# A change to a kernel

A Trainium2 kernel in raw Bass for eight cores. Each change is traced through the code before it is run; then its result is given, and at the end why.

## The inputs

From the reference program:

~~~python
D_MODEL = 1024
BATCH = 1
SEQ = 1024
DEPTH = 1
CHUNK = 64
PLE_DIM = 256
RET_HEADS = 4
RET_QK_DIM = 64
RET_V_DIM = 128
RET_ROT_BASE = 10000.0
ATT_Q_HEADS = 8
ATT_KV_HEADS = 2
ATT_HEAD_DIM = 64
WINDOW = 128
WINDOW_CHUNKS = WINDOW // CHUNK
ROPE_THETA = 500000.0
ROPE_DIM = ATT_HEAD_DIM // 4
D_FF = 2816
CONV_WIDTH = 3
LN_EPS = 1e-5
RMS_EPS = 1e-6
NEG_INF = -1e30
ALPHA = (2.0 * DEPTH) ** 0.25
BETA = (8.0 * DEPTH) ** -0.25
RET_Q_W = RET_HEADS * RET_QK_DIM
RET_V_W = RET_HEADS * RET_V_DIM
ATT_Q_W = ATT_Q_HEADS * ATT_HEAD_DIM
ATT_KV_W = ATT_KV_HEADS * ATT_HEAD_DIM
IN_WIDTHS = (RET_Q_W, RET_Q_W, RET_V_W, RET_V_W, ATT_Q_W, ATT_KV_W, ATT_KV_W)
IN_SCALES = (1.0, 1.0, BETA, 1.0, 1.0, 1.0, BETA)
IN_SPLITS = tuple(int(s) for s in np.cumsum(IN_WIDTHS)[:-1])
IN_COLS = sum(IN_WIDTHS)
MIX_WIDTH = RET_V_W + ATT_Q_W
kernel_name = "hybrid_retention_swa_sink_layer"
_drawn_inputs = setup_inputs
def setup_inputs(seed: int = 0) -> dict:
    key = jax.random.key(seed)
    ks = jax.random.split(key, 16)
    def nrm(k, shape, scale):
        return jax.random.normal(k, shape, jnp.float32) * scale
    x = nrm(ks[0], (BATCH, SEQ, D_MODEL), 1.0)
    p = nrm(ks[1], (DEPTH, BATCH, SEQ, PLE_DIM), 1.0)
    positions = (jax.random.randint(ks[2], (BATCH, 1), 0, 4096, jnp.int32)
                 + jnp.arange(SEQ, dtype=jnp.int32)[None, :])
    col_scale = jnp.concatenate([jnp.full((w,), s, jnp.float32) for w, s in zip(IN_WIDTHS, IN_SCALES)])
    w_in = nrm(ks[3], (DEPTH, D_MODEL, IN_COLS), D_MODEL ** -0.5) * col_scale
    w_out = nrm(ks[4], (DEPTH, MIX_WIDTH, D_MODEL), MIX_WIDTH ** -0.5 * BETA)
    attn_sinks = nrm(ks[5], (DEPTH, ATT_Q_HEADS), 0.5)
    ln1_g = 1.0 + nrm(ks[6], (DEPTH, D_MODEL), 0.02)
    ln1_b = nrm(ks[7], (DEPTH, D_MODEL), 0.02)
    w_up = nrm(ks[8], (DEPTH, D_MODEL, 2 * D_FF), D_MODEL ** -0.5)
    conv_w = nrm(ks[9], (DEPTH, CONV_WIDTH, 2 * D_FF), CONV_WIDTH ** -0.5)
    conv_b = nrm(ks[10], (DEPTH, 2 * D_FF), 0.02)
    w_down = nrm(ks[11], (DEPTH, D_FF, D_MODEL), D_FF ** -0.5 * BETA)
    ln2_g = 1.0 + nrm(ks[12], (DEPTH, D_MODEL), 0.02)
    ln2_b = nrm(ks[13], (DEPTH, D_MODEL), 0.02)
    w_ple_gate = nrm(ks[14], (DEPTH, D_MODEL, D_MODEL), D_MODEL ** -0.5)
    w_ple_proj = nrm(ks[15], (DEPTH, PLE_DIM, D_MODEL), PLE_DIM ** -0.5)
    return {"x": x, "p": p, "positions": positions, "w_in": w_in, "w_out": w_out,
            "attn_sinks": attn_sinks, "ln1_g": ln1_g, "ln1_b": ln1_b, "w_up": w_up,
            "conv_w": conv_w, "conv_b": conv_b, "w_down": w_down, "ln2_g": ln2_g,
            "ln2_b": ln2_b, "w_ple_gate": w_ple_gate, "w_ple_proj": w_ple_proj}
def setup_inputs(seed=0):
    import zlib
    import numpy as np
    out = dict(_drawn_inputs(seed))
    spreads = {}
    factors = {'attn_sinks': 8.0,
     'ln1_g': 2.9,
     'ln1_b': 3.079,
     'conv_b': 7.234,
     'ln2_g': 3.214,
     'ln2_b': 3.055}
    for name, (base, spread) in spreads.items():
        noise = np.random.default_rng([zlib.crc32(name.encode()), seed]).standard_normal(out[name].shape)
        drawn = base * np.exp(spread * noise) if base else spread * noise
        out[name] = __import__('jax').numpy.asarray(drawn.astype(out[name].dtype))
    for name, factor in factors.items():
        out[name] = (out[name] * factor).astype(out[name].dtype)
    return out
~~~

## The kernel

This version passes the check below. Parts that the changes do not touch are left out, as marked.

~~~python
import itertools
import numpy as np
import concourse.bass as bass
from concourse import mybir
from contextlib import ExitStack
P = 128
CORES = 8
TOKENS = 1024
MODEL = 1024
NK = MODEL // P
CHUNK = 64
RET_HEADS, RET_QK, RET_V = 4, 64, 128
PAIRS = RET_HEADS // 2
Q_HEADS, KV_HEADS, HEAD = 8, 2, 64
GROUP = Q_HEADS // KV_HEADS
FF = 2816
NF = FF // P
ROPE_DIM = HEAD // 4
HALF_R, HALF_A = RET_QK // 2, ROPE_DIM // 2
ALPHA = 2.0 ** 0.25
LN_EPS, RMS_EPS = 1e-5, 1e-6
HALO = 2
QW = P + HALO
WIN = 2 * P
Q0 = WIN - QW
PRE_T = TOKENS // P - 2
W = 512
MASKED = -1e30
WARM_UP = 8
ANGLE_MAGIC = 1.5 * 2.0 ** 23
TWO_PI = (6.28125, 1.9340515136718750e-3, 1.2551362e-6)
PI_BELOW = 3.1415925
EXCHANGE = [(d + HALF_A) % ROPE_DIM if d < ROPE_DIM else d for d in range(32)]
A_FREQ_R, A_FREQ_A, A_FREQ_PRE = 0, 1, 2
A_END = A_FREQ_PRE + HALF_R
B_QDEC = 0
B_KDEC = B_QDEC + PAIRS * QW
B_KDEC_PRE = B_KDEC + RET_HEADS
B_SDEC = B_KDEC_PRE + PRE_T * RET_HEADS
B_IDENT = B_SDEC + PAIRS
B_DECAY = B_IDENT + P
B_DECAY_H = B_DECAY + RET_HEADS * P
B_END = B_DECAY_H + RET_HEADS * HALO
C_PREV_MASK, C_HALO_KEEP = 0, 1
S_SINK, S_SINK_H, S_LN1 = 2, 6, 8
S_END = S_LN1 + 2 * NK
UNIT = 2048
SLOTS = 14
PREVIOUS = ["xT0", "xT1", "xT2", "x0", "x1", "x2"]
OTHERS = ["xw", "rk_hi", "x0_hi", "x1_hi", "x2_hi", "kx"]
GATES = 4
UNITS = ["rk", "xw", "rk_hi", "akv", "rq", "aq0", "aq1", "rg0", "rg1", "rv0", "rv1", "xT0", "xT1", "xT2", "x0", "x0_hi",
         "x1", "x1_hi", "x2", "x2_hi", "kx", "out3", "out0", "out1", "out2"]
LEAD = ["rk", "akv"]
LEAD_CUTS = (0, 1, 2, 4, 6, NK)
SLOT = {"akv": 0, "rq": 1, "aq0": 2, "aq1": 3, "rg0": 4, "rg1": 5, "xT0": 6, "xT1": 7, "rk": 8, "rv0": 9, "rv1": 10,
        "rk_hi": 11, "xw": 12, "xT2": 13, "x0": 0, "x1": 1, "x2": 2, "x0_hi": 3, "x1_hi": 4, "x2_hi": 5, "kx": 6, "out3": 7,
        "out0": 8, "out1": 11, "out2": 13}
TURNS = [4, 5, 1, 2, 0, 6, 9, 10, 8, 11]
GATE_HI = [12, 7, 13, 3]
_ffn = [f"up{f}" for f in range(NF)]
for _j in reversed(range(NF // 2)):
    _ffn.insert(2 * _j + 2, f"down{_j}")
GATE_PARTS = 4
GATE_FROM = 4
for _j in range(GATES):
    _ffn.insert(_ffn.index(f"up{GATE_FROM + 1 + _j * GATE_PARTS}") + 1, f"gate{_j}")
_ring = list(TURNS)
for _u in _ffn:
    SLOT[_u] = _ring.pop(0)
    if not _u.startswith("gate"):
        _ring.append(SLOT[_u])
UNITS += _ffn
SHARED = [u for u in UNITS if u not in PREVIOUS + OTHERS + LEAD] + ["ple"]
def build(nc, lead, xw, x_units, w_units, cst_a_in, cst_q_in, cst_b_in, small_in, pos_in, conv_in, ln2, pT_in, out):
    fp32, f32r = mybir.dt.float32, mybir.dt.float32r
    ALU, ACT, AX = mybir.AluOpType, mybir.ActivationFunctionType, mybir.AxisListType
    ctx = ExitStack()
    with ctx:
        offsets = {}
        place = {"next": nc.sbuf_base + (-nc.sbuf_base) % 64}
        def sb(name, shape, dt=fp32):
            t = nc.alloc_sbuf_tensor_at(name, [P] + list(shape), dt, offset=place["next"])
            offsets[t.name] = place["next"]
            size = 4 * int(np.prod(shape))
            place["next"] += size + (-size) % 32
            assert place["next"] <= nc.sbuf_top, name
            return t
        def over(name, first, shape, dt=fp32):
            return nc.alloc_sbuf_tensor_at(name, [P] + list(shape), dt, offset=offsets[first.name])
        def sem(name):
            return ctx.enter_context(nc.semaphore(name))
        slots = [sb(f"slot{j}", [UNIT]) for j in range(SLOTS)]
        parts = [over(f"part{j}", slots[j], [UNIT], f32r) for j in range(SLOTS)]
        rk_hi, rk_lo = parts[SLOT["rk_hi"]][:, :], parts[SLOT["rk"]][:, :]
        xT = slots[SLOT["xw"]][:, :].rearrange("p (k t) -> p k t", k=NK)
        cst_a, cst_b = sb("cst_a", [A_END]), sb("cst_b", [B_END])
        small = sb("small", [S_END])
        conv = sb("conv", [NF, 8])
        ones_rms, ones_ln, alpha_ident = sb("ones_rms", [P]), sb("ones_ln", [P]), sb("alpha_ident", [P])
        spare = sb("spare", [1])
        minus_half, eps_rms, eps_ln = sb("minus_half", [1]), sb("eps_rms", [1]), sb("eps_ln", [1])
        res, res_sq = sb("res", [NK, QW]), sb("res_sq", [NK, QW])
        mixT, hT = sb("mixT", [NK, QW]), sb("hT", [NK, QW])
        rstd1, bias_h, halo = sb("rstd1", [QW]), sb("bias_h", [NK]), sb("halo", [NK, HALO])
        newton = sb("newton", [QW])
        pT = sb("pT", [2, P])
        ple_w = over("ple_w", res, [UNIT])
        assert offsets[res.name] + 4 * UNIT <= offsets[mixT.name]
        x_hi = [over("x_hi0", res, [UNIT], f32r), over("x_hi1", mixT, [UNIT], f32r)]
        first_half = place["next"]
        xT2_hi = sb("xT2_hi", [UNIT], f32r)
        tall_hi = {"xT0": x_hi[0][:, :], "xT1": x_hi[1][:, :], "xT2": xT2_hi[:, :]}
        flat_hi = {f"x{j}": parts[SLOT[f"x{j}_hi"]][:, :] for j in range(3)}
        N_TRIG = 2 * WIN + PRE_T * HALF_R
        posi, pos = sb("posi", [WIN + PRE_T], mybir.dt.int32), sb("pos", [WIN + PRE_T])
# ... lines 117 to 127 left out
        k_pre = sb("k_pre", [PRE_T, RET_HEADS * RET_QK])
        k_hi = over("k_hi", rk_raw, [PRE_T, RET_HEADS * RET_QK], f32r)
        assert offsets[rk_raw.name] + 4 * PRE_T * RET_HEADS * RET_QK <= offsets[rkT.name]
        k_lo = over("k_lo", k_pre, [PRE_T, RET_HEADS * RET_QK], f32r)
        w_sums, w_sum, x_sum = over("w_sums", rq_rot, [4, NK]), over("w_sum", sin, [NK]), over("x_sum", by_sin, [QW])
        kx = slots[SLOT["kx"]][:, :].rearrange("p (k c) -> p k c", k=NK)
        hg = over("hg", k_pre, [NK, QW + 1])
        state_p, state_o = sb("state_p", [PAIRS, RET_V]), sb("state_o", [PAIRS, RET_V])
# ... lines 136 to 156 left out
        sig, o = sb("sig", [MODEL]), sb("o", [MODEL])
        assert max(place["next"], place["end"]) <= nc.sbuf_top
        gate_hi = [parts[j][:, :] for j in GATE_HI]
        ident = cst_b[:, B_IDENT:B_DECAY]
# ... lines 161 to 172 left out
        banks = [ctx.enter_context(nc.psum_tensor(f"bank{j}", [P, W], fp32)) for j in range(8)]
        def bank(j):
            return banks[j][:, :]
        U_BANK, D_BANK, T_BANK, GATE_BANK = ((6, 7), (0, 2)), (3, 1), (6, 7, 1, 2), (0, 3, 6)
        OUT_BANK, GROUPS = (0, 7, 6), (slice(0, 3), slice(3, 6), slice(6, NK))
        Z_TILES = (slice(0, 2), slice(2, 5), slice(5, NK))
        Z_LAST = Z_TILES[-1]
        PIECES = (slice(0, W), slice(W, 2 * W - P), slice(2 * W - P, 2 * W))
        def before(u):
            return next((v for v in reversed(UNITS[:UNITS.index(u)]) if SLOT[v] == SLOT[u]), None)
        landed = {u: sum(SLOT[v] == SLOT[u] and v not in OTHERS + LEAD for v in UNITS[:n + 1])
                  for n, u in enumerate(UNITS)}
        def unit(u, shape, buffer=slots):
            t = buffer[SLOT[u]][:, :]
            return t.rearrange("p (a b) -> p a b", a=shape[0]) if len(shape) == 2 else \
                t.rearrange("p (a b c) -> p a b c", a=shape[0], b=shape[1])
        unit_in = [sem(f"unit_in{j}") for j in range(SLOTS)]
        lead_in = {u: [sem(f"{u}_in{j}") for j in range(len(LEAD_CUTS) - 1)] for u in ("rk", "xw", "akv")}
        cst_a_s, cst_q_s, cst_b_s, pos_s, small_s, conv_s, pT_s, gains_s = (
            sem(n) for n in ("cst_a", "cst_q", "cst_b", "pos", "small", "conv", "pT", "gains"))
        out_s = sem("out")
        filled, alpha_s = sem("filled"), sem("alpha")
        angle_s, sine_s = sem("angle"), sem("sine")
        proj_rk, proj_ak, proj_rq, proj_aq, proj_v, proj_rg = (
            sem("proj_" + n) for n in ("rk", "ak", "rq", "aq", "v", "rg"))
        raw_rk, raw_ak, raw_rq, raw_aq = (sem("raw_" + n) for n in ("rk", "ak", "rq", "aq"))
        swap_rk, swap_rq = sem("swap_rk"), sem("swap_rq")
        rot_rk, rot_ak, rot_rq, rot_aq = (sem("rot_" + n) for n in ("rk", "ak", "rq", "aq"))
        v_s, v_even_s, silu_s = sem("v"), sem("v_even"), sem("silu")
        rk_hi_s, rk_lo_s, xT_lo_s, x_lo_s, x_hi_s = (
            sem(n) for n in ("rk_hi", "rk_lo", "xT_lo", "x_lo", "x_hi"))
        pre_proj, pre_read, pre_rot, k_hi_s, k_lo_s = (sem(n) for n in ("pre_proj", "pre_read", "pre_rot", "k_hi", "k_lo"))
        kprev_T, kprev_s = sem("kprev_T"), sem("kprev")
        r_score, r_decayed = sem("r_score"), sem("r_decayed")
        a_score, a_max, a_rest, a_exp, a_prob, a_pT, a_pT_s, a_y, a_mix = (
            sem("a_" + n) for n in ("score", "max", "rest", "exp", "prob", "pT", "pT_s", "y", "mix"))
        kx_done, kx_s, own_done, own_s, st_done, st_s = (
            sem(n) for n in ("kx_done", "kx", "own_done", "own", "st_done", "st"))
        r_y, r_sq, r_ms, r_rstd, r_mix = (sem("r_" + n) for n in ("y", "sq", "ms", "rstd", "mix"))
        o_done, r_added = sem("o_done"), sem("r_added")
        l_weights, l_mean, l_x, l_sq, l_var, l_rstd, l_z, l_h, l_halo = (
            sem("l_" + n) for n in ("weights", "mean", "x", "sq", "var", "rstd", "z", "h", "halo"))
        u_done, c_init, c_a, c_done, gelu_s, g_mul, g_hi_s, g_lo_s, down_hi_s, down_lo_s, d_done, d_half = (
            sem(n) for n in ("u_done", "c_init", "c_a", "c_done", "gelu", "g_mul", "g_hi", "g_lo", "down_hi", "down_lo",
                             "d_done", "d_half"))
        ple_s, l_hg, l_h_last, u0_s = (sem(n) for n in ("ple", "l_hg", "l_h_last", "u0"))
        ple_done, centred_d, centred_a = sem("ple_done"), sem("centred_d"), sem("centred_a")
        n_var, n_rstd, n_cg, n_h, n_T, n_hi, n_lo = (
            sem("n_" + n) for n in ("var", "rstd", "cg", "h", "T", "hi", "lo"))
        gate_hi_s, gate_lo_s = sem("gate_hi"), sem("gate_lo")
        gt_done, sig_s, gt_add = (sem(n) for n in ("gt_done", "sig", "gt_add"))
        dve_s, act_s = sem("dve"), sem("act")
        FILLS = 7
        GATE_TASKS = GATES * GATE_PARTS
        QUARTER = MODEL // 4
        def gate_part(q):
            return q // GATE_PARTS, slice(q % GATE_PARTS * (UNIT // GATE_PARTS),
                                          (q % GATE_PARTS + 1) * (UNIT // GATE_PARTS))
        def wait_unit(engine, u):
            engine.wait_ge(unit_in[SLOT[u]], 16 * landed[u])
        def lead_tile(u, j):
            a, b = LEAD_CUTS[j:j + 2]
            return slots[SLOT[u]][:, a * WIN:b * WIN]
        def lead_part(u, j):
            a, b = LEAD_CUTS[j:j + 2]
            flat, at = (xw, 0) if u == "xw" else (lead, LEAD.index(u) * P * UNIT)
            return flat[at + a * P * WIN:at + b * P * WIN].rearrange("(p c) -> p c", p=P)
        def last_use(u):
            kind = u.rstrip("0123456789")
            j = int(u[len(kind):] or 0)
            return {"rk": (pre_proj, PRE_T), "rk_hi": (pre_proj, PRE_T), "xw": (l_x, 1),
                    "akv": (proj_v, 1), "rq": (proj_rq, 1), "aq": (proj_aq, j + 1), "rg": (proj_rg, j + 1),
                    "rv": (st_done, 1), "kx": (st_done, 1),
                    "xT": (pre_proj, 2 * j + 2),
                    "x": (kx_done, NK), "x0_hi": (kx_done, NK), "x1_hi": (kx_done, NK), "x2_hi": (kx_done, NK),
                    "out": (o_done, (1, 2, 2, 3)[j % 4]),
                    "up": (u_done, 2 * j + 2), "down": (down_lo_s, 2 * j + 2)}[kind]
        block = ctx.enter_context(nc.Block())
        @block.sync
        def _(sp):
            def load(u):
                if before(u):
                    sp.wait_ge(*last_use(before(u)))
                src = x_units[PREVIOUS.index(u)] if u in PREVIOUS else w_units[SHARED.index(u)]
                sp.dma_start(slots[SLOT[u]][:, :], src).then_inc(unit_in[SLOT[u]], 16)
            for j in range(len(LEAD_CUTS) - 1):
                sp.dma_start(lead_tile("rk", j), lead_part("rk", j)).then_inc(lead_in["rk"][j], 16)
                if j % 2:
                    sp.dma_start(lead_tile("akv", j), lead_part("akv", j)).then_inc(lead_in["akv"][j], 16)
                if j == 2:
                    sp.dma_start(posi[:, :], pos_in).then_inc(pos_s, 16)
                    sp.dma_start(cst_a[:, :], cst_a_in).then_inc(cst_a_s, 16)
            load("rq")
            sp.dma_start(cst_b[:, 0:B_IDENT], cst_q_in).then_inc(cst_q_s, 16)
            for u in ("aq0", "aq1", "rg0", "rg1"):
                load(u)
            sp.dma_start(small[:, :], small_in).then_inc(small_s, 16)
            sp.dma_start(cst_b[:, B_IDENT:B_END], cst_b_in).then_inc(cst_b_s, 16)
            for u in UNITS[UNITS.index("rv0"):UNITS.index("kx")]:
                if u not in OTHERS:
                    load(u)
            sp.dma_start(pT[:, :, :], pT_in).then_inc(pT_s, 16)
            sp.dma_start(conv[:, :, :], conv_in).then_inc(conv_s, 16)
            for u in UNITS[UNITS.index("out3"):]:
                if u == f"up{NF // 2}":
                    sp.wait_ge(o_done, 3)
                    sp.dma_start(gains[:, :, :], ln2).then_inc(gains_s, 16)
                load(u)
            sp.wait_ge(l_var, 1)
            sp.wait_ge(l_h, Z_LAST.start)
            sp.wait_ge(l_h_last, 1)
            sp.dma_start(ple_w[:, :], w_units[SHARED.index("ple")]).then_inc(ple_s, 16)
            for n, cols in enumerate(PIECES):
                sp.wait_ge(gt_add, n + 1)
                sp.dma_start(out[:, cols], o[:, cols]).then_inc(out_s, 16)
            sp.wait_ge(out_s, 16 * len(PIECES))
        @block.tensor
        def _(pe):
            mm = nc.tensor.matmul
            def three(dst, a_hi, a_lo, b_hi, b_lo, first, last):
                mm(dst, a_hi, b_hi, start=first, stop=False)
                mm(dst, a_hi, b_lo, start=False, stop=False)
                return mm(dst, a_lo, b_hi, start=False, stop=last)
            def columns(dst, w, x):
                for k in range(NK):
                    last = mm(dst, w(k), x(k), start=k == 0, stop=k == NK - 1)
                return last
            def tokens(dst, x, w):
                for k in range(NK):
                    last = mm(dst, x(k), w(k), start=k == 0, stop=k == NK - 1)
                return last
            def window(k):
                return xT[:, k, :]
            def queries(k):
                return xT[:, k, Q0:WIN]
            pe.wait_ge(filled, 1)
            for _ in range(WARM_UP):
                mm(bank(6)[:, 0:P], ones_rms[:, :], ones_rms[:, :], start=True, stop=True)
            rk_w, akv_w = unit("rk", (NK, 256)), unit("akv", (NK, 256))
            RK_BANK = (0, 7)
            def lead_piece(u, k):
                if k in LEAD_CUTS:
                    pe.wait_ge(lead_in[u][LEAD_CUTS.index(k)], 16)
            for k in range(NK):
                lead_piece("rk", k)
                lead_piece("xw", k)
                for n in range(PAIRS):
                    last = mm(bank(RK_BANK[n])[:, 0:WIN], rk_w[:, k, n * P:(n + 1) * P], window(k), start=k == 0,
                              stop=k == NK - 1)
                    if k == NK - 1:
                        last.then_inc(proj_rk, 1)
                lead_piece("akv", k)
                last = mm(bank(1)[:, 0:WIN], akv_w[:, k, 0:P], window(k), start=k == 0, stop=k == NK - 1)
                if k == NK - 1:
                    last.then_inc(proj_ak, 1)
                for b in range(2):
                    last = mm(bank(2)[:, b * P:(b + 1) * P], xT[:, k, b * P:(b + 1) * P], akv_w[:, k, P:2 * P],
                              start=k == 0 and b == 0, stop=k == NK - 1 and b == 1, skip_group_check=True)
            last.then_inc(proj_v, 1)
            def project(u, dst, done):
                wait_unit(pe, u)
                w = unit(u, (NK, 256))
                for n in range(2):
                    last = columns(dst[:, n * QW:(n + 1) * QW], lambda k: w[:, k, n * P:(n + 1) * P], queries)
                last.then_inc(done, 1)
            project("rq", bank(4), proj_rq)
            project("aq0", bank(6), proj_aq)
            pe.wait_ge(raw_rk, 2)
            project("aq1", bank(7), proj_aq)
            project("rg0", bank(5), proj_rg)
            pe.wait_ge(raw_aq, 1)
            project("rg1", bank(6), proj_rg)
            pe.wait_ge(raw_rq, 1)
            def att_scores():
                pe.wait_ge(rot_aq, 2)
                pe.wait_ge(v_s, 1)
                for e in range(2):
                    dst = bank(1 + e).rearrange("p (c g k) -> p c g k", c=2, g=KV_HEADS)
                    runs = [(0, P, CHUNK), (CHUNK, CHUNK, CHUNK)] if e == 0 else [(0, P, P)]
                    for cp in range(2):
                        for at, key, size in runs:
                            last = mm(dst[:, cp, :, at:at + size],
                                      aqT[:, e, 2 * cp:2 * cp + 2, :].rearrange("p c i -> p (c i)"),
                                      akT[:, :, key:key + size], start=True, stop=True)
                    last.then_inc(a_score, 1)
                mm(bank(0)[0:GROUP * HALO, 0:2 * P].rearrange("p (g k) -> p g k", g=KV_HEADS),
                   aqT_h[:, :, :].rearrange("p c i -> p (c i)"), akT[:, :, 0:P], start=True, stop=True)\
                    .then_inc(a_score, 1)
            rv_w = [unit(f"rv{p}", (NK, 256)) for p in range(PAIRS)]
            for b in range(2):
                if b:
# ... lines 364 to 372 left out
            def transpose(dst, src, rows=P):
                return nc.tensor.transpose(dst, src, ident[0:rows, 0:rows])
# ... lines 375 to 385 left out
            PRE_BANK = (7, 0)
            for t in range(PRE_T):
                if t == 0:
                    pe.wait_ge(raw_aq, 2)
                    pe.wait_ge(rk_lo_s, 1)
                elif t == 1:
                    pe.wait_ge(a_exp, 3)
# ... lines 393 to 455 left out
            def retention_out(h):
                return bank(1 + h // 2)[:, (h % 2) * QW:(h % 2 + 1) * QW]
            def values_of(block, h):
                return rv[:, block, h * RET_V:(h + 1) * RET_V]
# ... lines 460 to 475 left out
            OUT_TILES = [range(g.start, g.stop) for g in GROUPS]
            def out_part(n, heads, first, last):
                for k in heads:
                    for m in OUT_TILES[n]:
                        w = unit(f"out{m // 2}", (NK, 256))
                        i = m - OUT_TILES[n][0]
                        ins = mm(bank(OUT_BANK[n])[:, i * QW:(i + 1) * QW], w[:, k, (m % 2) * P:(m % 2 + 1) * P],
                                 mixT[:, k, :], start=first and k == heads[0] and i == 0,
                                 stop=last and k == heads[-1] and m == OUT_TILES[n][-1], skip_group_check=True)
                return ins
# ... lines 486 to 544 left out
                def high(half):
                    cols = slice(half * W, (half + 1) * W)
                    mm(bank(D_BANK[half]), g_hi[:, f % 4, :], down_hi[:, f % 3, cols], start=f == 0, stop=False)
                    mm(bank(D_BANK[half]), g_hi[:, f % 4, :], down_lo[:, f % 3, cols], start=False, stop=False)
                    if f == 0:
                        pe.wait_ge(alpha_s, 1)
                        for k in range(4 * half, 4 * half + 4):
                            mm(bank(D_BANK[half])[:, (k % 4) * P:(k % 4 + 1) * P], hT[:, k, HALO:QW],
                               alpha_ident[:, :], start=False, stop=False)
                def low(half):
                    cols = slice(half * W, (half + 1) * W)
                    if half == 0:
                        pe.wait_ge(g_lo_s, f + 1)
                    return mm(bank(D_BANK[half]), g_lo[:, f % 4, :], down_hi[:, f % 3, cols], start=False,
                              stop=f == NF - 1)
# ... lines 560 to 573 left out
            def embed(parts):
                for q, k in parts:
                    dst = bank(4 + q // 2)[:, q % 2 * QUARTER:(q % 2 + 1) * QUARTER]
                    last = mm(dst, pT[:, k, :], ple_rows[:, k, q * QUARTER:(q + 1) * QUARTER], start=k == 0, stop=k == 1)
                return last
            EMBED = [(q, k) for q in range(4) for k in range(2)]
# ... lines 580 to 587 left out
            def turn(q):
                pe.wait_ge(n_h, q + 1)
                for i in range(2):
                    last = transpose(bank(T_BANK[q])[:, i * P:(i + 1) * P],
                                     h2[:, q * QUARTER + i * P:q * QUARTER + (i + 1) * P])
                last.then_inc(n_T, 1)
            def gate_columns(k, piece):
                return slice((k % 2) * MODEL + piece.start, (k % 2) * MODEL + piece.stop)
            def gate_high_rows(n, k):
                dst = bank(GATE_BANK[n])[:, 0:PIECES[n].stop - PIECES[n].start]
                cols = gate_columns(k, PIECES[n])
                if n == 0 and k % 2 == 0:
                    pe.wait_ge(n_hi, k // 2 + 1)
                mm(dst, h2T_hi[:, k, :], gate_hi[k // 2][:, cols], start=k == 0, stop=False)
                mm(dst, h2T_hi[:, k, :], parts[SLOT[f"gate{k // 2}"]][:, cols], start=False, stop=False)
            def gate_low_rows(n, k):
                dst = bank(GATE_BANK[n])[:, 0:PIECES[n].stop - PIECES[n].start]
                if n == 0 and k % 4 == 0:
                    pe.wait_ge(n_lo, k // 4 + 1)
                return mm(dst, h2T_lo[:, k, :], gate_hi[k // 2][:, gate_columns(k, PIECES[n])], start=False,
                          stop=k == NK - 1)
# ... lines 609 to 622 left out
            last.then_inc(gt_done, 1)
            for n in range(1, len(PIECES)):
                for k in range(NK):
                    gate_high_rows(n, k)
# ... lines 627 to 629 left out
        @block.scalar
        def _(act):
            A = nc.scalar.activation
            steps = {"n": 0}
            def copy(dst, src):
                return A(dst, src, ACT.Copy)
            def split_hi(dst, u):
                act.wait_ge(unit_in[SLOT[u]], 16 * landed[u])
                return copy(dst, slots[SLOT[u]][:, :])
            for j in range(len(LEAD_CUTS) - 1):
                act.dma_start(lead_tile("xw", j), lead_part("xw", j)).then_inc(lead_in["xw"][j], 16)
                if j % 2 == 0:
                    act.dma_start(lead_tile("akv", j), lead_part("akv", j)).then_inc(lead_in["akv"][j], 16)
            act.wait_ge(filled, 1)
            copy(newton[:, 0:P], ones_rms[:, :])
            def swap(dst, src, done):
                for at in (0, RET_QK):
                    for a, b in ((at, at + HALF_R), (at + HALF_R, at)):
                        act.dma_start(dst[a:a + HALF_R, :], src[b:b + HALF_R, :]).then_inc(done, 16)
            for j in range(len(LEAD_CUTS) - 1):
                act.wait_ge(lead_in["rk"][j], 16)
            copy(rk_hi, slots[SLOT["rk"]][:, :]).then_inc(rk_hi_s, 1)
            for n in range(PAIRS):
                act.wait_ge(proj_rk, n + 1)
                copy(rk_raw[:, n, :], bank((0, 7)[n])[:, 0:WIN]).then_inc(raw_rk, 1)
            act.wait_ge(proj_ak, 1)
            copy(ak_raw[:, :], bank(1)[:, 0:WIN]).then_inc(raw_ak, 1)
            act.wait_ge(proj_v, 1)
            copy(av[:, :, :].rearrange("p b e -> p (b e)"), bank(2)[:, 0:256]).then_inc(v_s, 1)
            act.wait_ge(raw_rk, 2)
            swap(rk_sw, rk_raw[:, :, :].rearrange("p n t -> p (n t)"), swap_rk)
# ... lines 661 to 663 left out
            act.wait_ge(proj_rq, 1)
            copy(rq_raw[:, :, :].rearrange("p n t -> p (n t)"), bank(4)[:, 0:2 * QW]).then_inc(raw_rq, 1)
            for j in range(2):
                act.wait_ge(proj_aq, j + 1)
                copy(aq_raw[:, 2 * j:2 * j + 2, :].rearrange("p n t -> p (n t)"), bank(6 + j)[:, 0:2 * QW])\
                    .then_inc(raw_aq, 1)
                if j == 0:
# ... lines 671 to 673 left out
            def tall_split(j):
                split_hi(tall_hi[f"xT{j}"], f"xT{j}").then_inc(x_hi_s, 1)
            tall_split(0)
            def flat_split(j):
                act.wait_ge(*last_use(before(f"x{j}_hi")))
                split_hi(flat_hi[f"x{j}"], f"x{j}").then_inc(x_hi_s, 1)
            def exps(n, src, dst, rows, blocks):
                act.wait_ge(a_max, n + 1)
                act.wait_ge(a_rest, n // 2 + 1)
                for b in range(blocks):
                    A(dst[0:rows, b, :], src[0:rows, b * P:(b + 1) * P], ACT.Exp, bias=stat[0:rows, n, 1, b:b + 1],
                      scale=HEAD ** -0.5, accum_out=stat[0:rows, n, 2, b:b + 1])
                A(stat[0:rows, n, 4, 0:blocks], stat[0:rows, n, 3, 0:blocks], ACT.Exp).then_inc(a_exp, 1)
# ... lines 687 to 691 left out
            act.wait_ge(proj_v, 2)
            copy(rv[:, 0, :], bank(3)).then_inc(v_s, 1)
            for j in range(2):
                flat_split(j)
            act.wait_ge(proj_v, 3)
            copy(rv[:, 1, :], bank(4)).then_inc(v_s, 1)
            flat_split(2)
            for j in range(2):
# ... lines 700 to 702 left out
            for e in range(2):
                act.wait_ge(a_pT, e + 1)
                copy(probsT[:, e, :, :].rearrange("p b q -> p (b q)"), bank(1 + e)).then_inc(a_pT_s, 1)
            act.wait_ge(a_pT, 3)
            copy(probsT_h[:, :, :].rearrange("p g q -> p (g q)"), bank(3)[:, 0:16]).then_inc(a_pT_s, 1)
            for t in range(PRE_T):
                act.wait_ge(pre_rot, t + 1)
                copy(k_hi[:, t, :], k_pre[:, t, :]).then_inc(k_hi_s, 1)
            act.wait_ge(a_y, 1)
            for e in range(2):
                copy(mixT[:, 4:8, HALO + e * CHUNK:HALO + (e + 1) * CHUNK],
                     bank(4)[:, e * 256:(e + 1) * 256].rearrange("p (c i) -> p c i", c=GROUP))
            copy(mixT[:, 4:8, 0:HALO], bank(5)[:, 0:8].rearrange("p (c i) -> p c i", c=GROUP)).then_inc(a_mix, 1)
            def take_kx(k):
                act.wait_ge(kx_done, k + 1)
                copy(kx[:, k, :], bank((7, 0)[k % 2])[:, 0:256]).then_inc(kx_s, 1)
            for k in range(NK):
                take_kx(k)
# ... lines 721 to 737 left out
            def rsqrt(y, v, eps):
                A(y, v, ACT.Ln, bias=eps).then_inc(act_s, 1)
                steps["n"] += 1
                act.wait_ge(act_s, steps["n"])
                return A(y, y, ACT.Exp, scale=-0.5)
# ... lines 743 to 752 left out
            for m in range(Z_LAST.start):
                act.wait_ge(l_z, 1 if m < Z_TILES[0].stop else 2)
                A(hT[:, m, HALO:QW], res[:, m, HALO:QW], ACT.Identity, bias=ln1_b[:, m:m + 1]).then_inc(l_h, 1)
            act.wait_ge(conv_s, 16)
            def down_split(f):
                if f % 2 == 0:
                    wait_unit(act, f"down{f // 2}")
                if f >= 3:
                    act.wait_ge(d_done, f - 2)
                copy(down_hi[:, f % 3, :], unit(f"down{f // 2}", (2, MODEL))[:, f % 2, :]).then_inc(down_hi_s, 1)
            def conv_first(f, part):
                if f == 0:
                    act.wait_ge(u0_s, part + 1)
                act.wait_ge(u_done, 2 * f + part + 1)
                if f >= 2 and part == 0:
                    act.wait_ge(g_mul, f - 1)
                par = conv[:, f, part * 4:part * 4 + 4]
                u = bank(U_BANK[f % 2][part]) if f else u0[:, part, :]
                A(conv_ab[:, f % 2, part, :], u[:, HALO:QW], ACT.Identity,
                  scale=par[:, 2:3], bias=par[:, 3:4]).then_inc(c_init, 1)
            def gate_high(q):
                j, cols = gate_part(q)
                wait_unit(act, f"gate{j}")
                copy(gate_hi[j][:, cols], slots[SLOT[f"gate{j}"]][:, cols]).then_inc(gate_hi_s, 1)
            down_split(0)
            for f in range(NF):
# ... lines 779 to 794 left out
        def _(dve):
            V = nc.vector
            steps = {"n": 0}
            def own(ins):
                ins.then_inc(dve_s, 1)
                steps["n"] += 1
            def settle():
                dve.wait_ge(dve_s, steps["n"])
            def split_lo(dst, src, hi):
                return V.tensor_tensor(dst, src, hi.bitcast(fp32), ALU.subtract)
            def unit_lo(u, hi):
                return split_lo(parts[SLOT[u]][:, :], slots[SLOT[u]][:, :], hi)
            dve.wait_ge(pos_s, 16)
            dve.wait_ge(cst_a_s, 16)
# ... lines 809 to 828 left out
            for part in TWO_PI:
                for turns in (turns_hi, turns_lo):
                    own(V.scalar_tensor_tensor(out=ang, in0=turns, scalar=-part, in1=ang, op0=ALU.mult, op1=ALU.add))
                    settle()
            own(V.tensor_scalar(ang, ang, PI_BELOW, -PI_BELOW, ALU.min, ALU.max))
            settle()
            V.tensor_copy(cos[:, :], ang).then_inc(angle_s, 1)
            dve.wait_ge(rk_hi_s, 1)
            dve.wait_ge(proj_rk, 2)
            split_lo(rk_lo, slots[SLOT["rk"]][:, :], rk_hi).then_inc(rk_lo_s, 1)
            dve.wait_ge(sine_s, 2)
            own(V.tensor_tensor(cos[:, :], cos[:, :], cos[:, :], ALU.mult))
            settle()
            own(V.tensor_scalar(cos[:, :], cos[:, :], -2.0, 1.0, ALU.mult, ALU.add))
            settle()
            def rotate(raw, swapped, trig, toks, n, products_read=None):
                if products_read is not None:
                    dve.wait_ge(*products_read)
                width = toks.stop - toks.start
# ... lines 848 to 864 left out
            def tables(view, c):
                shape = [P, PRE_T, RET_HEADS, HALF_R]
                return V.tensor_tensor(view, c.unsqueeze(2).to_broadcast(shape),
                                       k_decay_pre.unsqueeze(3).to_broadcast(shape), ALU.mult)
            for j in range(2):
                dve.wait_ge(raw_aq, j + 1)
                a, b = rotate(aq_raw[:, 2 * j:2 * j + 2, :], None, trig_a, slice(Q0, WIN), 2,
                              (rot_aq, 1) if j else (rot_ak, 1))
                V.tensor_tensor(aqT_h[:, 2 * j:2 * j + 2, :], a[:, :, 0:HALO], b[:, :, 0:HALO], ALU.add)
                for e in range(2):
# ... lines 875 to 892 left out
            def tall_lo(j):
                dve.wait_ge(x_hi_s, j + 1)
                unit_lo(f"xT{j}", tall_hi[f"xT{j}"]).then_inc(xT_lo_s, 1)
            def flat_lo(j):
                dve.wait_ge(x_hi_s, PRE_T // 2 + j + 1)
                unit_lo(f"x{j}", flat_hi[f"x{j}"]).then_inc(x_lo_s, 1)
            def row_max(n, scores, rows, blocks):
                own(V.reduce_max(stat[0:rows, n, 0, 0:blocks], scores[0:rows, :].rearrange("p (b k) -> p b k", k=P),
                                 AX.X))
            def both(j):
                return stat[:, 0:2, j, :], stat[0:GROUP * HALO, 2, j, 0:KV_HEADS]
            def att_max():
                sinks = sink.unsqueeze(1).to_broadcast([P, 2, 4]), sink_h
                for top, snk in zip(both(0), sinks):
                    own(V.scalar_tensor_tensor(out=top, in0=top, scalar=HEAD ** -0.5, in1=snk, op0=ALU.mult,
                                               op1=ALU.max))
                settle()
                for neg, top, count in zip(both(1), both(0), (2, 1)):
                    V.tensor_scalar(neg, top, -1.0, None, ALU.mult).then_inc(a_max, count)
                for rest, snk, top in zip(both(3), sinks, both(0)):
                    V.tensor_tensor(rest, snk, top, ALU.subtract).then_inc(a_rest, 1)
            def att_normalise(n, dst, rows, blocks):
                dve.wait_ge(a_exp, n + 1)
                total = stat[0:rows, n, 5, 0:blocks]
                own(V.tensor_tensor(total, stat[0:rows, n, 2, 0:blocks], stat[0:rows, n, 4, 0:blocks], ALU.add))
                settle()
                own(V.reciprocal(total, total))
                settle()
                V.tensor_tensor(dst, dst, total.unsqueeze(2).to_broadcast([rows, blocks, P]), ALU.mult)\
                    .then_inc(a_prob, 1)
# ... lines 923 to 942 left out
            def pre_lo(t):
                dve.wait_ge(k_hi_s, t + 1)
                split_lo(k_lo[:, t, :], k_pre[:, t, :], k_hi[:, t, :]).then_inc(k_lo_s, 1)
            for t in range(PRE_T):
                dve.wait_ge(pre_proj, t + 1)
# ... lines 948 to 976 left out
            def row_sums(j):
                wait_unit(dve, f"out{j}")
                own(V.reduce_sum(w_sums[:, j, :], unit(f"out{j}", (NK, 256)), AX.X))
# ... lines 980 to 1001 left out
            def refine(y, v, eps, tmp):
                own(V.scalar_tensor_tensor(out=tmp, in0=y, scalar=-0.5, in1=y, op0=ALU.mult, op1=ALU.mult))
                settle()
                own(V.scalar_tensor_tensor(out=tmp, in0=v, scalar=eps, in1=tmp, op0=ALU.add, op1=ALU.mult))
                settle()
                own(V.scalar_tensor_tensor(out=y, in0=tmp, scalar=1.5, in1=y, op0=ALU.add, op1=ALU.mult))
                settle()
# ... lines 1009 to 1025 left out
            def with_gain(n):
                tiles = GROUPS[n]
                shape = [P, tiles.stop - tiles.start, QW]
                dve.wait_ge(r_added, n + 1)
                V.tensor_tensor(hg[:, tiles, 0:QW], res[:, tiles, :], ln1_g[:, tiles].unsqueeze(2).to_broadcast(shape),
                                ALU.mult).then_inc(l_hg, 1)
# ... lines 1032 to 1043 left out
            def by_tile(x):
                return x.unsqueeze(2).to_broadcast([P, NK, HALO])
# ... lines 1046 to 1048 left out
            for n, tiles in enumerate(Z_TILES):
# ... lines 1050 to 1056 left out
                if n == 1:
                    settle()
                    V.tensor_tensor(hT[:, :, 0:HALO], halo[:, :, :], by_tile(bias_h[:, :]), ALU.add)\
                        .then_inc(l_halo, 1)
            dve.wait_ge(l_z, len(Z_TILES))
            V.tensor_tensor(hT[:, Z_LAST, HALO:QW], res[:, Z_LAST, HALO:QW],
                            ln1_b[:, Z_LAST].unsqueeze(2).to_broadcast([P, NK - Z_LAST.start, P]), ALU.add)\
# ... lines 1064 to 1077 left out
            def down_rest(f):
                dve.wait_ge(down_hi_s, f + 1)
                split_lo(down_lo[:, f % 3, :], unit(f"down{f // 2}", (2, MODEL))[:, f % 2, :], down_hi[:, f % 3, :])\
                    .then_inc(down_lo_s, 1)
            def conv_taps(f, part):
                dve.wait_ge(c_init, 2 * f + part + 1)
                par = conv[:, f, part * 4:part * 4 + 4]
                c = conv_ab[:, f % 2, part, :]
                for back in (1, 2):
                    u = (bank(U_BANK[f % 2][part]) if f else u0[:, part, :])[:, HALO - back:QW - back]
                    last = V.scalar_tensor_tensor(out=c, in0=u, scalar=par[:, 2 - back:3 - back], in1=c, op0=ALU.mult,
                                                  op1=ALU.add)
                    if back == 1:
                        own(last)
                        settle()
                last.then_inc((c_a, c_done)[part], 1)
            def gated(f):
# ... lines 1095 to 1104 left out
                dve.wait_ge(g_mul, f + 1)
                split_lo(g_lo[:, f % 4, :], g_ff[:, f % 2, :], g_hi[:, f % 4, :]).then_inc(g_lo_s, 1)
            def gate_low(q):
                j, cols = gate_part(q)
                dve.wait_ge(gate_hi_s, q + 1)
                split_lo(parts[SLOT[f"gate{j}"]][:, cols], slots[SLOT[f"gate{j}"]][:, cols], gate_hi[j][:, cols])\
                    .then_inc(gate_lo_s, 1)
# ... lines 1112 to 1155 left out
        def _(pool):
            G = nc.gpsimd
# ... lines 1158 to 1165 left out
            pool.wait_ge(alpha_s, 1)
            def split_lo(dst, src, hi):
                return G.tensor_tensor(dst, src, hi.bitcast(fp32), ALU.subtract)
            def unit_lo(u, hi):
                return split_lo(parts[SLOT[u]][:, :], slots[SLOT[u]][:, :], hi)
# ... lines 1171 to 1176 left out
def constants():
# ... lines 1178 to 1190 left out
    in_query = np.concatenate([np.arange(P - HALO, P), np.arange(P)])
    to_state = PRE_T * P - 1.0 - np.arange(PRE_T * P).reshape(PRE_T, P).T
    for h, g in enumerate(gamma):
        decay = np.where(same, g ** np.abs(i - j), np.where(later, g ** np.maximum(i - j, 0), 0.0))
# ... lines 1195 to 1203 left out
def kernel(x, p, positions, w_in, w_out, attn_sinks, ln1_g, ln1_b, w_up, conv_w, conv_b,
# ... lines 1205 to 1211 left out
    pos = np.asarray(positions)[0]
    def by_partition(w):
        return w.reshape(-1, P, w.shape[1]).transpose(1, 0, 2).reshape(P, -1)
    heads = np.arange(Q_HEADS * HEAD).reshape(KV_HEADS, GROUP, HEAD).transpose(1, 0, 2).reshape(-1)
    aq = w_in[:, 1536 + heads]
    w_out = w_out[np.concatenate([np.arange(512), 512 + heads]), :]
    units = {"rq": w_in[:, 0:256], "rk": w_in[:, 256:512], "akv": w_in[:, 2048:2304]}
    for j in range(2):
        cols = slice(j * 256, (j + 1) * 256)
        units[f"rv{j}"], units[f"rg{j}"] = w_in[:, 512:1024][:, cols], w_in[:, 1024:1536][:, cols]
        units[f"aq{j}"] = aq[:, cols]
    for j in range(4):
        units[f"out{j}"] = w_out[:, j * 256:(j + 1) * 256]
        units[f"gate{j}"] = w_gate[j * 256:(j + 1) * 256]
    units["ple"] = w_ple
    units = {u: by_partition(w) for u, w in units.items()}
    def cut(w):
        return np.concatenate([w[:, i * WIN:j * WIN].reshape(-1) for i, j in itertools.pairwise(LEAD_CUTS)])
    lead = a(np.concatenate([cut(units[u]) for u in LEAD]))
    for f in range(NF):
        units[f"up{f}"] = np.concatenate([by_partition(w_up[:, half * FF + f * P:half * FF + (f + 1) * P])
                                          for half in range(2)], 1)
    for j in range(NF // 2):
        units[f"down{j}"] = by_partition(w_down[j * 256:(j + 1) * 256])
    w_units = a(np.stack([units[u] for u in SHARED]))
    cst_a, cst_b = constants()
    sinks = np.asarray(attn_sinks)[0]
    own = np.repeat(sinks.reshape(KV_HEADS, 2, 2).transpose(2, 1, 0).reshape(2, 4), CHUNK, axis=0)
    halo = np.zeros((P, KV_HEADS), np.float32)
    halo[:GROUP * HALO] = np.repeat(sinks.reshape(KV_HEADS, GROUP).T, HALO, axis=0)
    norms = [np.asarray(t)[0].reshape(NK, P).T for t in (ln1_g, ln1_b)]
    conv = a(np.concatenate([conv_w, conv_b[None]], 0).reshape(4, 2, NF, P).transpose(3, 2, 1, 0).reshape(P, NF, 8))
    ln2 = a(np.tile(np.stack([np.asarray(t)[0] for t in (ln2_g, ln2_b)]), (P, 1, 1)))
    front = (PRE_T + 1) * P
    x_all = np.concatenate([np.zeros((front, MODEL), x.dtype), x])
    pos_all = np.concatenate([np.zeros(front, pos.dtype), pos])
    in_maps = []
    for c in range(CORES):
        t0 = c * P
        before, window = x_all[t0:t0 + PRE_T * P], x_all[t0 + PRE_T * P:t0 + front + P]
        x_units = [by_partition(before[j * 256:(j + 1) * 256].T) for j in range(PRE_T // 2)] + \
                  [by_partition(before[j * 256:(j + 1) * 256]) for j in range(PRE_T // 2)]
        core = np.zeros((P, 2), np.float32)
        core[:, C_PREV_MASK], core[:, C_HALO_KEEP] = (MASKED, 0.0) if c == 0 else (0.0, 1.0)
        in_maps.append({
            "lead": lead, "xw": cut(by_partition(window.T)), "x_units": a(np.stack(x_units)), "w_units": w_units,
            "cst_a_in": cst_a, "cst_q_in": a(cst_b[:, 0:B_IDENT]), "cst_b_in": a(cst_b[:, B_IDENT:B_END]),
            "small_in": a(np.concatenate([core, own, halo] + norms, 1)),
            "pos_in": a(np.concatenate([np.tile(pos_all[t0 + PRE_T * P:t0 + front + P], (P, 1)),
                                        pos_all[t0:t0 + PRE_T * P].reshape(PRE_T, P).T], 1)),
            "conv_in": conv, "ln2": ln2,
            "pT_in": a(by_partition(p[t0:t0 + P].T).reshape(P, 2, P)),
        })
    nc = bass.Bass("TRN2", target_bir_lowering=False)
    args = {n: nc.dram_tensor(n, t.shape, mybir.dt.from_np(t.dtype), kind="ExternalInput").ap()
            for n, t in in_maps[0].items()}
    args["out"] = nc.dram_tensor("out", (P, MODEL), mybir.dt.float32, kind="ExternalOutput").ap()
    build(nc, **args)
    r = run_bass_kernel_spmd(nc, in_maps, core_ids=list(range(CORES)))
    return np.concatenate([r.results[c]["out"] for c in range(CORES)]).reshape(1, TOKENS, MODEL)
~~~

## The check

Each version is built for the chip and then run in the instruction-level simulator with its race detector on. The run must end, and the outputs must be finite and agree with the reference within bounds. A version can fail by a data race, a semaphore race, a deadlock, NaN or inf, wrong values, a read of memory that it has not written, or a refusal by the build. The simulator fills memory that was never written with NaN and refuses most reads of bytes that still belong to an earlier tile.

## Change 1, to the kernel above

~~~diff
--- before.py
+++ after.py
@@ -51,9 +51,9 @@
 GATES = 4
 UNITS = ["rk", "xw", "rk_hi", "akv", "rq", "aq0", "aq1", "rg0", "rg1", "rv0", "rv1", "xT0", "xT1", "xT2", "x0", "x0_hi",
          "x1", "x1_hi", "x2", "x2_hi", "kx", "out3", "out0", "out1", "out2"]
-LEAD = ["rk", "akv"]
+LEAD = ["akv", "rk", "xw"]
 LEAD_CUTS = (0, 1, 2, 4, 6, NK)
-SLOT = {"akv": 0, "rq": 1, "aq0": 2, "aq1": 3, "rg0": 4, "rg1": 5, "xT0": 6, "xT1": 7, "rk": 8, "rv0": 9, "rv1": 10,
+SLOT = {"akv": 4, "rq": 1, "aq0": 2, "aq1": 3, "rg0": 0, "rg1": 5, "xT0": 6, "xT1": 7, "rk": 8, "rv0": 9, "rv1": 10,
         "rk_hi": 11, "xw": 12, "xT2": 13, "x0": 0, "x1": 1, "x2": 2, "x0_hi": 3, "x1_hi": 4, "x2_hi": 5, "kx": 6, "out3": 7,
         "out0": 8, "out1": 11, "out2": 13}
 TURNS = [4, 5, 1, 2, 0, 6, 9, 10, 8, 11]
@@ -72,7 +72,7 @@
         _ring.append(SLOT[_u])
 UNITS += _ffn
 SHARED = [u for u in UNITS if u not in PREVIOUS + OTHERS + LEAD] + ["ple"]
-def build(nc, lead, xw, x_units, w_units, cst_a_in, cst_q_in, cst_b_in, small_in, pos_in, conv_in, ln2, pT_in, out):
+def build(nc, lead, x_units, w_units, cst_a_in, cst_q_in, cst_b_in, small_in, pos_in, conv_in, ln2, pT_in, out):
     fp32, f32r = mybir.dt.float32, mybir.dt.float32r
     ALU, ACT, AX = mybir.AluOpType, mybir.ActivationFunctionType, mybir.AxisListType
     ctx = ExitStack()
@@ -187,7 +187,7 @@
             return t.rearrange("p (a b) -> p a b", a=shape[0]) if len(shape) == 2 else \
                 t.rearrange("p (a b c) -> p a b c", a=shape[0], b=shape[1])
         unit_in = [sem(f"unit_in{j}") for j in range(SLOTS)]
-        lead_in = {u: [sem(f"{u}_in{j}") for j in range(len(LEAD_CUTS) - 1)] for u in ("rk", "xw", "akv")}
+        lead_in = [sem(f"lead_in{j}") for j in range(len(LEAD_CUTS) - 1)]
         cst_a_s, cst_q_s, cst_b_s, pos_s, small_s, conv_s, pT_s, gains_s = (
             sem(n) for n in ("cst_a", "cst_q", "cst_b", "pos", "small", "conv", "pT", "gains"))
         out_s = sem("out")
@@ -230,13 +230,13 @@
                                           (q % GATE_PARTS + 1) * (UNIT // GATE_PARTS))
         def wait_unit(engine, u):
             engine.wait_ge(unit_in[SLOT[u]], 16 * landed[u])
-        def lead_tile(u, j):
-            a, b = LEAD_CUTS[j:j + 2]
-            return slots[SLOT[u]][:, a * WIN:b * WIN]
-        def lead_part(u, j):
-            a, b = LEAD_CUTS[j:j + 2]
-            flat, at = (xw, 0) if u == "xw" else (lead, LEAD.index(u) * P * UNIT)
-            return flat[at + a * P * WIN:at + b * P * WIN].rearrange("(p c) -> p c", p=P)
+        FIRST, STEP = SLOT[LEAD[0]], SLOT[LEAD[1]] - SLOT[LEAD[0]]
+        assert [SLOT[u] for u in LEAD] == [FIRST + i * STEP for i in range(3)]
+        lead_tiles = over("lead_tiles", slots[FIRST], [3, STEP, UNIT])
+        def lead_piece(j):
+            a, b = (WIN * k for k in LEAD_CUTS[j:j + 2])
+            return (lead_tiles[:, :, 0, a:b],
+                    lead[3 * P * a:3 * P * b].rearrange("(p u c) -> p u c", p=P, u=3))
         def last_use(u):
             kind = u.rstrip("0123456789")
             j = int(u[len(kind):] or 0)
@@ -255,10 +255,8 @@
                     sp.wait_ge(*last_use(before(u)))
                 src = x_units[PREVIOUS.index(u)] if u in PREVIOUS else w_units[SHARED.index(u)]
                 sp.dma_start(slots[SLOT[u]][:, :], src).then_inc(unit_in[SLOT[u]], 16)
-            for j in range(len(LEAD_CUTS) - 1):
-                sp.dma_start(lead_tile("rk", j), lead_part("rk", j)).then_inc(lead_in["rk"][j], 16)
-                if j % 2:
-                    sp.dma_start(lead_tile("akv", j), lead_part("akv", j)).then_inc(lead_in["akv"][j], 16)
+            for j in range(0, len(LEAD_CUTS) - 1, 2):
+                sp.dma_start(*lead_piece(j)).then_inc(lead_in[j], 16)
                 if j == 2:
                     sp.dma_start(posi[:, :], pos_in).then_inc(pos_s, 16)
                     sp.dma_start(cst_a[:, :], cst_a_in).then_inc(cst_a_s, 16)
@@ -310,18 +308,14 @@
                 mm(bank(6)[:, 0:P], ones_rms[:, :], ones_rms[:, :], start=True, stop=True)
             rk_w, akv_w = unit("rk", (NK, 256)), unit("akv", (NK, 256))
             RK_BANK = (0, 7)
-            def lead_piece(u, k):
+            for k in range(NK):
                 if k in LEAD_CUTS:
-                    pe.wait_ge(lead_in[u][LEAD_CUTS.index(k)], 16)
-            for k in range(NK):
-                lead_piece("rk", k)
-                lead_piece("xw", k)
+                    pe.wait_ge(lead_in[LEAD_CUTS.index(k)], 16)
                 for n in range(PAIRS):
                     last = mm(bank(RK_BANK[n])[:, 0:WIN], rk_w[:, k, n * P:(n + 1) * P], window(k), start=k == 0,
                               stop=k == NK - 1)
                     if k == NK - 1:
                         last.then_inc(proj_rk, 1)
-                lead_piece("akv", k)
                 last = mm(bank(1)[:, 0:WIN], akv_w[:, k, 0:P], window(k), start=k == 0, stop=k == NK - 1)
                 if k == NK - 1:
                     last.then_inc(proj_ak, 1)
@@ -636,10 +630,8 @@
             def split_hi(dst, u):
                 act.wait_ge(unit_in[SLOT[u]], 16 * landed[u])
                 return copy(dst, slots[SLOT[u]][:, :])
-            for j in range(len(LEAD_CUTS) - 1):
-                act.dma_start(lead_tile("xw", j), lead_part("xw", j)).then_inc(lead_in["xw"][j], 16)
-                if j % 2 == 0:
-                    act.dma_start(lead_tile("akv", j), lead_part("akv", j)).then_inc(lead_in["akv"][j], 16)
+            for j in range(1, len(LEAD_CUTS) - 1, 2):
+                act.dma_start(*lead_piece(j)).then_inc(lead_in[j], 16)
             act.wait_ge(filled, 1)
             copy(newton[:, 0:P], ones_rms[:, :])
             def swap(dst, src, done):
@@ -647,7 +639,7 @@
                     for a, b in ((at, at + HALF_R), (at + HALF_R, at)):
                         act.dma_start(dst[a:a + HALF_R, :], src[b:b + HALF_R, :]).then_inc(done, 16)
             for j in range(len(LEAD_CUTS) - 1):
-                act.wait_ge(lead_in["rk"][j], 16)
+                act.wait_ge(lead_in[j], 16)
             copy(rk_hi, slots[SLOT["rk"]][:, :]).then_inc(rk_hi_s, 1)
             for n in range(PAIRS):
                 act.wait_ge(proj_rk, n + 1)
@@ -1225,9 +1217,9 @@
         units[f"gate{j}"] = w_gate[j * 256:(j + 1) * 256]
     units["ple"] = w_ple
     units = {u: by_partition(w) for u, w in units.items()}
-    def cut(w):
-        return np.concatenate([w[:, i * WIN:j * WIN].reshape(-1) for i, j in itertools.pairwise(LEAD_CUTS)])
-    lead = a(np.concatenate([cut(units[u]) for u in LEAD]))
+    def cut(*three):
+        return np.concatenate([np.stack([w[:, i * WIN:j * WIN] for w in three], 1).reshape(-1)
+                               for i, j in itertools.pairwise(LEAD_CUTS)])
     for f in range(NF):
         units[f"up{f}"] = np.concatenate([by_partition(w_up[:, half * FF + f * P:half * FF + (f + 1) * P])
                                           for half in range(2)], 1)
@@ -1254,7 +1246,7 @@
         core = np.zeros((P, 2), np.float32)
         core[:, C_PREV_MASK], core[:, C_HALO_KEEP] = (MASKED, 0.0) if c == 0 else (0.0, 1.0)
         in_maps.append({
-            "lead": lead, "xw": cut(by_partition(window.T)), "x_units": a(np.stack(x_units)), "w_units": w_units,
+            "lead": a(cut(units["akv"], units["rk"], by_partition(window.T))), "x_units": a(np.stack(x_units)), "w_units": w_units,
             "cst_a_in": cst_a, "cst_q_in": a(cst_b[:, 0:B_IDENT]), "cst_b_in": a(cst_b[:, B_IDENT:B_END]),
             "small_in": a(np.concatenate([core, own, halo] + norms, 1)),
             "pos_in": a(np.concatenate([np.tile(pos_all[t0 + PRE_T * P:t0 + front + P], (P, 1)),
~~~

### Trace

**Step 1. The hunks in order.**
- Layout: `LEAD` becomes `["akv", "rk", "xw"]`; `akv` moves from slot 0 to 4, `rg0` from 4 to 0.
- Signature: `build` loses `xw`.
- Semaphores: `lead_in` shrinks from three lists of five to one list of five.
- Helpers: `lead_tile` and `lead_part` go; `lead_tiles`, an overlay at slot 4 of shape [3, 4, 2048], and `lead_piece(j)` come.
- Sync engine: it issues pieces 0, 2, 4.
- Tensor engine: one wait per piece replaces three.
- Scalar engine: it issues pieces 1, 3, and waits on all five before the `rk_hi` copy.
- Host: `cut` interleaves three arrays, `lead` becomes per core, and the `"xw"` input goes.

**Step 2. Does the overlay reach the right bytes?** `FIRST` = 4 and `STEP` = 8 - 4 = 4. The assertion compares [4, 8, 12] with [4, 8, 12] and holds. Each slot is 4 x 2048 = 8192 bytes, a multiple of 32, so `sb` places the slots back to back from the first offset. Index u of `lead_tiles` steps 4 x 8192 = 32768 bytes: slots 4, 8 and 12 exactly. The declared overlay takes 98304 bytes from slot 4, ending at base + 131072. That passes the end of slot 13 (base + 114688) into the constants, but is below the usable partition size of about 208 KiB. Only `lead_tiles[:, :, 0, a:b]` is accessed; its highest byte is in slot 12. Bytes under slots 14 and 15 are never touched.

**Step 3. Is the destination pattern legal for a DMA?** It is 128 partitions, then 3 with a step of 8192 elements, then a contiguous run. The Trainium skill's DMA page warns that later dims advance inside the partition's row; here that is what is wanted, and the run stays inside the declared row of 24576 elements. Both sides have 128 as slowest dim. Piece 0 has 256-element runs, 1024 bytes, three per partition, so descriptors per engine are few.

**Step 4. Do host and device agree on the order?** `cut(units["akv"], units["rk"], by_partition(window.T))` stacks three [128, n] arrays on axis 1 into [128, 3, n] and flattens. The device reads `lead[3 * P * a:3 * P * b]` as `(p u c)` with u = 3.
- Piece 0: a = 0, b = 256, elements 0 to 98304, host block 128 x 3 x 256 = 98304.
- Piece 2: a = 512, b = 1024, start 196608, preceded by two blocks of 98304.
- Piece 4: a = 1536, b = 2048, ending at 786432 = 3 x 128 x 2048.

Index 0 is `akv` to slot 4, index 1 `rk` to slot 8, index 2 the window to slot 12. `xT` views slot 12, and `unit("rk")` and `unit("akv")` use `SLOT`. Values match; `window` is defined above the `in_maps.append`, and `itertools` remains used.

**Step 5. Are all pieces issued and awaited?** `range(0, 5, 2)` gives 0, 2, 4, and `range(1, 5, 2)` gives 1, 3. Each semaphore gets one increment of 16 and is waited at 16, so no sharing lets a partial completion pass. `if j == 2` is still reached, so `posi` and `cst_a` load.

The tensor loop waits at k = 0, 1, 2, 4, 6, on semaphores 0 to 4. At k = 0 piece 0 holds columns 0..255 of each unit, row k = 0. At k = 3 the row is in piece 2 (k 2..3), waited at k = 2. At k = 7 it is in piece 4, waited at k = 6. The deleted `xw` and `akv` waits are covered, since one semaphore now stands for all three units.

**Step 6. The split of `rk`.** The scalar engine waits for all five semaphores and then reads slot 8. The vector engine's `split_lo(rk_lo, ...)` waits for `rk_hi_s` and `proj_rk` 2, so both the copy and the projection have finished reading. `lead_in` was waited before each of those, so the write into slot 8 follows every lead DMA.

**Step 7. Slot 0 after the exchange: can `x0` overwrite `rg0` early, or its count be met wrongly?** `before("rg0")` is now None, so it loads at once. `landed["rg0"]` = 1, since no other counted unit precedes it in slot 0. `before("x0")` is `rg0`, giving the wait `(proj_rg, 1)`; that increment hangs on the last `rg0` matmul, which the page on the tensor engine says ends in program order. `x0` lands as 2, waited at 32. The tensor engine passed its wait at 16 before `proj_rg` rose, so the second increment cannot serve the first wait.

**Step 8. Slot 4: is `akv` dead before `x1_hi` is written?** `flat_split(1)` waits `last_use(before("x1_hi"))`, now `(proj_v, 1)`. It hangs on the final matmul of the lead loop, after every `akv_w` read. The DMA writes to slot 4 precede those reads. `x1_hi` is not counted in `landed`; neither is `akv`, a member of `LEAD`. So `up0`, slot 4 by `TURNS`, now has `landed` 1 rather than 2, and it is the only DMA so far on `unit_in[4]`. Its load waits `(kx_done, NK)` for `x1_hi`. The count closes.

**Step 9. Does the new wait of `x0` close a cycle?** The sync engine reaches `x0` after issuing `rq`, `aq0`, `aq1`, `rg0`, `rg1`, `rv0`, `rv1` and the three `xT` units, none of which has an earlier occupant. `proj_rg` 1 needs the weights `rq`, `aq0`, `aq1` and `rg0`, `raw_rk` 2 and the lead pieces. `raw_rk` comes from the scalar engine after lead waits and `proj_rk`. Nothing there needs `x0`.

**Step 10. Do lead DMAs overlap neighbours in flight?** Slots 5 (`rg1`), 6, 7, 9, 10 and 11 lie between the three runs. `rg1` may land while piece 4 is in flight. Runs are in bytes of slots 4, 8, 12 only, and pieces cover disjoint columns. No byte is shared; the pattern names no element twice.

**Step 11. Names left over.** The inner `lead_piece(u, k)` is deleted with its calls, so the outer function is unshadowed. `SHARED` is unchanged: `xw` was already excluded through `OTHERS`. The argument set from `in_maps[0]` matches the new signature. The left-out lines in `kernel` hold the definition of `a`, which printed lines already use the same way.

**Step 12. Weighing.** No fault follows. The riskiest new access is the three-run DMA into slots 4, 8 and 12, closed by the slot assertion and by `pe.wait_ge(lead_in[LEAD_CUTS.index(k)], 16)`. Next comes reuse of slots 0 and 4, closed by `proj_rg` 1 and `proj_v` 1. The forecast is that the version should pass, with a small remainder for how the tools treat the wide overlay.

Verdict before the run: it passes the check (chance of passing: 90 in 100).

### Result

The version read memory that it had not written, or went out of bounds.

~~~text
RuntimeError: Attempt to read data for sbuf tensor slot8_51 (id: 14) accessed memory that's potentially conflicting with
  - lead_tiles_156 (line 90, 
~~~

## Trying a fix

The message refuses a read made through slot8_51, the tensor of slot 8, because the bytes belong to lead_tiles_156. Line 90 is given for lead_tiles_156; the message is cut after it. `lead_piece(j)` now writes `rk` through `lead_tiles`, an overlay made by `over`, whereas `rk_w`, the `rk_hi` copy and the vector engine's `split_lo` still read `slots[SLOT["rk"]]`. The addresses and waits agree, but no write through slot 8's own tensor precedes the reads. The DMA writes through `lead_tiles` in `lead_piece(j)` set this off. A repair must read through the tensor that wrote. Slots 4 and 12 carry the same slip in `akv_w` and `xT`. Writing through each slot would need three DMAs per piece and undo the merge, so the readers change.

~~~diff
--- before.py
+++ after.py
@@ -94,5 +94,9 @@
         parts = [over(f"part{j}", slots[j], [UNIT], f32r) for j in range(SLOTS)]
         rk_hi, rk_lo = parts[SLOT["rk_hi"]][:, :], parts[SLOT["rk"]][:, :]
-        xT = slots[SLOT["xw"]][:, :].rearrange("p (k t) -> p k t", k=NK)
+        FIRST, STEP = SLOT[LEAD[0]], SLOT[LEAD[1]] - SLOT[LEAD[0]]
+        assert [SLOT[u] for u in LEAD] == [FIRST + i * STEP for i in range(3)]
+        lead_tiles = over("lead_tiles", slots[FIRST], [3, STEP, UNIT])
+        lead_flat = {u: lead_tiles[:, i, 0, :] for i, u in enumerate(LEAD)}
+        xT = lead_flat["xw"].rearrange("p (k t) -> p k t", k=NK)
         cst_a, cst_b = sb("cst_a", [A_END]), sb("cst_b", [B_END])
         small = sb("small", [S_END])
@@ -231,7 +235,4 @@
         def wait_unit(engine, u):
             engine.wait_ge(unit_in[SLOT[u]], 16 * landed[u])
-        FIRST, STEP = SLOT[LEAD[0]], SLOT[LEAD[1]] - SLOT[LEAD[0]]
-        assert [SLOT[u] for u in LEAD] == [FIRST + i * STEP for i in range(3)]
-        lead_tiles = over("lead_tiles", slots[FIRST], [3, STEP, UNIT])
         def lead_piece(j):
             a, b = (WIN * k for k in LEAD_CUTS[j:j + 2])
@@ -307,5 +308,5 @@
             for _ in range(WARM_UP):
                 mm(bank(6)[:, 0:P], ones_rms[:, :], ones_rms[:, :], start=True, stop=True)
-            rk_w, akv_w = unit("rk", (NK, 256)), unit("akv", (NK, 256))
+            rk_w, akv_w = (lead_flat[u].rearrange("p (a b) -> p a b", a=NK) for u in ("rk", "akv"))
             RK_BANK = (0, 7)
             for k in range(NK):
@@ -641,5 +642,5 @@
             for j in range(len(LEAD_CUTS) - 1):
                 act.wait_ge(lead_in[j], 16)
-            copy(rk_hi, slots[SLOT["rk"]][:, :]).then_inc(rk_hi_s, 1)
+            copy(rk_hi, lead_flat["rk"]).then_inc(rk_hi_s, 1)
             for n in range(PAIRS):
                 act.wait_ge(proj_rk, n + 1)
@@ -828,5 +829,5 @@
             dve.wait_ge(rk_hi_s, 1)
             dve.wait_ge(proj_rk, 2)
-            split_lo(rk_lo, slots[SLOT["rk"]][:, :], rk_hi).then_inc(rk_lo_s, 1)
+            split_lo(rk_lo, lead_flat["rk"], rk_hi).then_inc(rk_lo_s, 1)
             dve.wait_ge(sine_s, 2)
             own(V.tensor_tensor(cos[:, :], cos[:, :], cos[:, :], ALU.mult))
~~~

All printed readers of the three lead units now name `lead_tiles`, which also wrote them, at the same bytes and behind the same waits. No allocation size or semaphore count changes. Two risks remain: a left-out line may read slot 4, 8 or 12 through `slots`, and the checker may treat the three separated runs as one span that includes slots 5 to 7 and 9 to 11. Gate pieces already alternate tensors by column range, which favours fine tracking, so a pass is more likely. Chance of passing: 80 in 100.

The patched version passed the check.

The run confirms the tensor name as the whole of the refusal; neither left-out lines nor the spacing of the three runs stopped it. It was not run on a chip and does not prove each changed reader alone. The patch only quiets the check: the same bytes move and are read behind the same waits. It gives up nothing of the merged DMA, and no printed reader is left to mend.

## Why change 1 failed

The deciding rule comes from the check's own statement: most reads are refused while their bytes still belong to another tensor, even at the same address. Before the change `lead_tile` wrote `slots[SLOT[u]]`, the tensor the readers used. Only the checker objects: the Trainium skill's SBUF page describes an operand as a start address with steps and counts, without a tensor name, and the `lead_in` waits order the data.

The trace in hindsight. Step 12 is the false step: "No fault follows" is wrong. Neither the slot assertion nor the `lead_in` wait closes the new access, because neither changes which tensor the readers name. Its remainder for "the wide overlay" points at the width, which the patched version keeps.

Step 4 stopped short at "`xT` views slot 12, and `unit("rk")` and `unit("akv")` use `SLOT`. Values match". Its order and addresses are right, but equal addresses were taken to suffice. Step 6 leaves the same gap at "The scalar engine waits for all five semaphores and then reads slot 8": the order is right, the two names were not compared.

Step 2 had the overlay in hand. The check's sentence about bytes that "still belong to an earlier tile", set beside `buffer[SLOT[u]][:, :]` with `buffer=slots` in `unit`, and `slots[SLOT["rk"]][:, :]` in the `rk_hi` copy, would have shown the refusal at the first read.

The recounted numbers hold: 98304 and 131072 bytes, the piece offsets ending at 786432, and `landed` of 1 for `up0` and 2 for `x0`.

To carry over. When a change makes any instruction write SBUF bytes through another tensor that overlaps the first, such as one made with `alloc_sbuf_tensor_at`, check that the reads of those bytes, until they are written again, use the same tensor; for most reads, matching addresses and semaphores do not satisfy the simulator's ownership rule.
